# A change to a kernel

A Trainium2 kernel in raw Bass. Each change is traced through the code before it is run; then its result is given, and at the end why.

## The inputs

From the reference program:

~~~python
D_MODEL = 1024
BATCH = 1
SEQ = 256
DEPTH = 1
ATT_PATTERNS = ((128, 1), (512, 4), (2048, 16))
N_ATT_GROUPS = 3
HEADS_PER_GROUP = 4
ATT_HEADS = N_ATT_GROUPS * HEADS_PER_GROUP
HEAD_DIM = 64
ATT_WIDTH = ATT_HEADS * HEAD_DIM
ATT_OUT_WIDTH = HEADS_PER_GROUP * HEAD_DIM
REL_BUCKETS = 32
REL_MAX_DIST = 2048
RWKV_HEADS = 8
RWKV_HEAD_DIM = 64
RWKV_WIDTH = RWKV_HEADS * RWKV_HEAD_DIM
DECAY_LORA = 64
ICLR_LORA = 64
GATE_LORA = 160
RWKV_SHIFT_WIDTH = 3 * RWKV_WIDTH + DECAY_LORA + ICLR_LORA + GATE_LORA
GN_EPS = 64e-5
N_BRANCHES = 2
IN_WIDTH = 3 * ATT_WIDTH + RWKV_SHIFT_WIDTH + N_BRANCHES * D_MODEL
N_EXPERT_GROUPS = 4
EXPERTS_PER_GROUP = 8
N_EXPERTS = N_EXPERT_GROUPS * EXPERTS_PER_GROUP
TOP_K = 2
D_EXPERT = 512
ROW_BLOCK = 256
NORM_EPS = 1e-6
NEG_INF = -1e30
DEPTH_2 = 2
D_MIX = D_MODEL
N_GROUPS = 4
GROUP_WIDTH = D_MIX // N_GROUPS
N_HEADS_GROUP = GROUP_WIDTH // HEAD_DIM
CONF_KERNEL = 31
SHORT_KERNEL = 3
FFN_KERNEL = 3
D_FF = 2816
BLOCK_Q = 128
def setup_inputs(seed=0):
    out = dict(first_inputs(seed))
    for name, value in second_inputs(seed + 1).items():
        if name != "x":
            out[name + "_2"] = value
    return out
def setup_inputs(seed=0):
    import zlib
    import numpy as np
    out = dict(_drawn_inputs(seed))
    spreads = {}
    factors = {'rwkv_ln_b': 3.449, 'b_expert_router': 2.835, 'conf_dw_b_2': 2.773, 'conf_ln_b_2': 6.32}
    for name, (base, spread) in spreads.items():
        noise = np.random.default_rng([zlib.crc32(name.encode()), seed]).standard_normal(out[name].shape)
        drawn = base * np.exp(spread * noise) if base else spread * noise
        out[name] = jnp.asarray(drawn.astype(out[name].dtype))
    for name, factor in factors.items():
        out[name] = (out[name] * factor).astype(out[name].dtype)
    return out
~~~

## The kernel

This version passes the check below. Parts that the changes do not touch are left out, as marked.

~~~python
import math
from contextlib import ExitStack
import numpy as np
import concourse.bass as bass
from concourse import mybir
class Shared:
    pass
ALU = mybir.AluOpType
ACT = mybir.ActivationFunctionType
AX = mybir.AxisListType.X
F32 = mybir.dt.float32
F32R = mybir.dt.float32r
I32 = mybir.dt.int32
P = 128
SEQ = 256
TT = SEQ // P
D = 1024
# ... lines 18 to 21 left out
HEAD = 64
# ... lines 23 to 31 left out
SUB = 64
# ... lines 33 to 37 left out
REC_BANKS = 6
def bucket_of(dist):
    d = np.maximum(dist.astype(np.float32), np.float32(1.0))
    large = 16 + (np.log(d / np.float32(16)) / np.float32(math.log(2048 / 16)) * np.float32(16)).astype(np.int32)
    return np.where(dist < 16, dist, np.minimum(large, 31))
def constants():
    s, t = np.arange(P)[:, None], np.arange(P)[None, :]
    same = s // SUB == t // SUB
    f = {}
    f["ident"] = (s == t)
    f["ones"] = np.ones((P, P))
    f["eps"] = np.full((P, 1), EPS)
    f["pair_ones"] = (s // HEAD == t // HEAD)
    row, col = np.arange(P)[:, None] % SUB, np.arange(SUB)[None, :]
    near = row // LEAF == col // LEAF
    f["beta_mask"] = np.concatenate([near & (row < col), row <= col], axis=1)
# ... lines 54 to 62 stand in the diff
    f["first_pick"] = np.broadcast_to(N_EXP - np.arange(N_EXP)[None, :], (P, N_EXP))
    f["iota"] = np.broadcast_to(np.arange(OVER * SLOTS)[None, :], (P, OVER * SLOTS))
    f["gn_eps"] = np.full((P, 1), GN_EPS)
    swap = np.zeros((P, P))
    for m in range(P):
        r = m % HEAD
        if r < 32:
# ... lines 70 to 73 left out
    inv = (10000.0 ** (-np.arange(0, HEAD, 2, dtype=np.float32) / np.float32(HEAD))).astype(np.float32)
    ang = (np.arange(SEQ, dtype=np.float32)[None, :] * inv[np.arange(P) % 32][:, None]).astype(np.float32)
    f["cos"] = np.cos(ang)
    f["sin"] = np.sin(ang)
    j, i = np.arange(P)[:, None], np.arange(SEQ)[None, :]
    ret = []
    for h in range(4):
        lg = math.log1p(-(2.0 ** (-5.0 - h)))
        ret.append(np.where(i >= j, np.exp(np.where(i >= j, i - j, 0) * lg), 0.0) * HEAD ** -0.5)
    f["retain"] = np.concatenate(ret, axis=1)
    f["past_neg"] = np.where(np.concatenate([j < i, (j < i)[:, 0:P]], axis=1), 0.0, NEG)
    f["down"] = (s >= t)
    at, cols, w = {}, [], 0
    for name, a in f.items():
        at[name] = (w, a.shape[1])
        cols.append(np.asarray(a, np.float32))
        w += a.shape[1]
    return np.ascontiguousarray(np.concatenate(cols, axis=1)), at
def bias_rows():
    out = np.zeros((35, BIAS_W + ATT_HEADS), np.float32)
    u = np.arange(BIAS_W)
    dist = 255 - u
    b = bucket_of(np.maximum(dist, 0))
    for row in range(32):
        out[row, :BIAS_W] = (b == row) & (dist >= 0)
    for g, dil in enumerate(DILATIONS):
        ok = (dist >= 0) & (dist % dil == 0) & (dist // dil <= WINDOW)
        out[32 + g, :BIAS_W] = np.where(ok, 0.0, NEG)
# ... lines 102 to 142 left out
        self.nc, self.at = nc, at
# ... lines 144 to 161 left out
    src = a["w_in"][0].rearrange("(c p) n -> p c n", p=P)[:, :, c0:c0 + 256]
    sp.dma_start(m.w_slots[gate_slot(g)][:, :, :], src).then_inc(m.w_landed[gate_slot(g)], 16)
def gate_tiles(pe, m, first, last):
    for n in range(first, last):
# ... lines 166 to 171 left out
        mm = pe.matmul(m.ps[:, REC_BANKS + j, 0:SEQ], m.w_slots[g % 2][:, k, j * P:(j + 1) * P], m.hT[:, k, :],
# ... lines 173 to 183 left out
def gate_in_parts(pe, m, g):
    pair = m.gate_pairs[g - WHOLE]
    for j in range(2):
        pe.wait_ge(m.gate_taken, 2 * g + j - 1)
        for part, (w, x) in enumerate(((0, m.x_hi), (0, m.x_lo), (1, m.x_hi))):
            if j == 0:
                pe.wait_ge(m.gate_lo if w else m.gate_hi, g - WHOLE + 1)
            for k in range(KC):
                mm = pe.matmul(m.ps[:, REC_BANKS + j, 0:SEQ], pair[:, w, k, j * P:(j + 1) * P], x[:, k, :],
                               start=(part == 0 and k == 0), stop=(part == 2 and k == KC - 1))
        mm.then_inc(m.gate_done, 1)
def take_gates(act, m, first, last):
    for half in range(first, last):
        act.wait_ge(m.gate_done, half + 1)
        g, j = divmod(half, 2)
        act.activation(m.sig[g][:, j, :], m.ps[:, REC_BANKS + j, 0:SEQ], ACT.Sigmoid).then_inc(m.gate_taken, 1)
# ... lines 200 to 205 left out
    src = a[name][0].rearrange("(c p) n -> p c n", p=P)[:, :, c0:c0 + width]
# ... lines 207 to 213 left out
    uses, at = [0] * BANKS, {}
    def use(name, b):
        at[name] = (b, uses[b])
# ... lines 217 to 232 left out
    uses, at = [0] * BANKS, {}
    def use(name, b):
        at[name] = (b, uses[b])
# ... lines 236 to 253 left out
def front_part(nc, m, a):
    UNITS = PROJECT_UNITS
    SPLITS = 2
    with ExitStack() as ctx:
# ... lines 258 to 273 left out
        filled, drained = m.filled, m.drained
# ... lines 275 to 353 left out
        def _(act):
            act.wait_ge(rows_zero, 1)
            n_vec = 0
            def row(name, dst_row, src, c0=0, c1=P):
                act.dma_start(vec_rows[dst_row:dst_row + src.shape[0], c0:c1], src).then_inc(vec_in, 16)
                return 1
            for name in ("norm1_gain", "norm2_gain", "rwkv_a0", "rwkv_k_k", "rwkv_k_a", "rwkv_ln_w", "rwkv_ln_b"):
                n_vec += row(name, VEC[name], a[name][0].rearrange("(c p) -> c p", p=P))
# ... lines 362 to 378 left out
            act.activation(rstd, rstd, ACT.Exp, scale=-0.5).then_inc(rstd_done, 1)
# ... lines 380 to 386 left out
            def att_logs(u):
                b = await_filled(act, ("norm", u))
                act.activation(att_log[:, 2 * u:2 * u + 2, :], m.ps[:, b, :].rearrange("p (c t) -> p c t", c=2),
                               ACT.Ln, bias=m.c("eps"), scale=1.0 / HEAD).then_inc(drained[b], 1)
            def att_rstds(odd):
                x = att_log[:, :, :].rearrange("p (c o) t -> p c o t", o=2)[:, :, odd, :]
                act.activation(x, x, ACT.Exp, scale=-0.5).then_inc(a_rstd, 1)
# ... lines 394 to 449 left out
        def _(pe):
            def free(name):
                b, n = FRONT_AT[name]
                if n:
                    pe.wait_ge(drained[b], n)
                return b
            def half(u, j):
                b = free(("w", u)) if j == 0 else bank(("w", u))
                for part, (w, x) in enumerate(((w_hi, x_hi), (w_hi, x_lo), (w_lo, x_hi))):
                    if j == 0:
                        pe.wait_ge(split_lo if part == 2 else split_hi, u + 1)
                    for k in range(KC):
                        cut = slice(j * P, (j + 1) * P)
# ... lines 463 to 473 left out
            def first_unit():
                banks = [free(("w", 0)), free("w_first")]
                def chunk(part, k):
                    w, x = ((w_hi, x_hi), (w_lo, x_hi), (w_hi, x_lo))[part]
                    for j in range(2):
                        mm = pe.matmul(m.ps[:, banks[j], 0:SEQ], w[:, 0, k, j * P:(j + 1) * P], x[:, k, :],
                                       start=(part == 0 and k == 0), stop=(part == 2 and k == KC - 1))
                        if part == 2 and k == KC - 1:
                            mm.then_inc(filled[banks[j]], 1)
# ... lines 483 to 520 left out
            def scores(p, ends):
                if not ends:
                    pe.wait_ge(a_normed, 6 if p == 0 else 12)
                for j, (t, groups, keys) in enumerate(((0, (0, 1, 2), P), (1, (0, 1), SEQ), (1, (2,), SEQ))):
                    for g in groups:
                        c = 2 * g + p
                        at = (g - groups[0]) * keys
                        for r in range(2):
# ... lines 529 to 532 left out
                            rows = slice(r * HEAD, r * HEAD + HEAD)
# ... lines 534 to 546 left out
            def outputs(p):
# ... lines 548 to 550 left out
                for t in range(2):
                    tiles = [(g, 0, g) for g in range(3)] if t == 0 else [(3 + 2 * g + k, k, g) for g in range(3) for k in range(2)]
                    for n, (tile, k, g) in enumerate(tiles):
                        for r in range(2):
                            col = (4 * g + 2 * p + r) * HEAD
                            mm = pe.matmul(m.ps[r * HEAD:r * HEAD + HEAD, b, t * P:(t + 1) * P], m.v_att[:, k, col:col + HEAD],
# ... lines 557 to 608 left out
        def _(dve):
# ... lines 610 to 666 left out
            def masked(h):
                p, r = divmod(h, 2)
                for t in range(2):
# ... lines 670 to 674 left out
                    for j in ((0,), (1, 2))[t]:
# ... lines 676 to 679 left out
                        dve.scalar_tensor_tensor(
                            prob[:, r, at:at + ng * keys].rearrange("p (g k) -> p g k", g=ng),
                            m.ps[:, b, 0:ng * keys].rearrange("p (g k) -> p g k", g=ng), HEAD ** -0.5,
# ... lines 683 to 738 left out
def recurrence_part(nc, m, a):
    PAIRS = 4
    with ExitStack() as ctx:
# ... lines 742 to 744 left out
        def squares(n, k=1):
            return sb(n, [P, 16, k, SUB])
        w_upto, gate, key, o_raw = (sb(n, [P, 8, P]) for n in ("w_upto", "gate", "key", "o_raw"))
        alpha_rho = sb("alpha_rho", [P, 8, 2, P])
        beta = sb("beta", [P, 8, P])
# ... lines 750 to 753 left out
        rate = sb("rate", [P, 8, P])
# ... lines 755 to 757 left out
        n1_t, n2, n2_t = sq, sq_t, q4
        leaf_t, rho_beta = from_beta[:, :, 0, :], from_beta[:, :, 1, :]
        alpha_kappa, rho_kappa = from_kappa[:, :, 0, :], from_kappa[:, :, 1, :]
        leaf, rest = low[:, :, 0, :], low[:, :, 1, :]
        beta_room, kappa_room, mu_room = sb("beta_z", [P, 16, P]), sb("kappa_z", [P, 16, P]), sb("mu_tok", [P, 16, P])
        def pair(x):
            return x.rearrange("p (c t) -> p c t", c=2)
# ... lines 765 to 771 stand in the diff
        tanh_w = q_room[:, 0:2, :].rearrange("p a b -> p (a b)")
        sig_g = q_room[:, 2:6, :].rearrange("p (c t) n -> p c (t n)", c=2)
        centred_sq, o_scale = beta_room[:, 0:8, :], beta_room[:, 8:16, :]
        bonus = low[:, :, :, :].rearrange("p (h i) k n -> p h (i k n)", h=2)
        bonus_raw, bonus_v = (bonus[:, h, :].rearrange("p (c n) -> p c n", n=P) for h in range(2))
        beta_z = beta_room[:, :, :].rearrange("p (t c f) n -> p t c (f n)", t=TT, c=2)
        kappa_z = kappa_room[:, :, :].rearrange("p (t c f) n -> p t c (f n)", t=TT, c=2)
        q_T = q_room[:, :, :].rearrange("p (t f) n -> p t f n", t=TT)
# ... lines 780 to 782 left out
        mu_tok = mu_room[:, :, :].rearrange("p (t k f) n -> p t k (f n)", t=TT, k=2)
        def mu_of(g):
            return mu_tok[:, g // 2, :, :].rearrange("p k (f r d) -> p k f r d", f=PAIRS, r=2)[:, :, :, g % 2, :]
        def applied(b):
            return m.ps[:, b, :].rearrange("p (f k d) -> p k f d", f=PAIRS, k=2)
# ... lines 788 to 790 left out
            return x.rearrange("p (c t) n -> p c (t n)", t=TT)
        filled, drained = m.filled, m.drained
        ones_set, mixed, lora_act, kk_raw, kk_squared = (
            sem("ones_set"), sem("mixed"), sem("lora_act"), sem("kk_raw"), sem("kk_squared"))
        clamped, rooted, operands, start_x, state_done = (
            sem("clamped"), sem("rooted"), sem("operands"), sem("start_x"), sem("state_done"))
        centred, o_squared, o_rstd, bonus_in = (
# ... lines 798 to 808 stand in the diff
        def low_unit(g):
            return beta_unit(g) + 2
        block = ctx.enter_context(nc.Block())
        @block.gpsimd
        def _(pool):
            pool.memset(tanh_w[:, :], 1.0).then_inc(ones_set, 1)
        @block.sync
        def _(sp):
# ... lines 817 to 819 left out
            for q in (U_Q, U_Q + 1):
                sp.wait_ge(drained[q % REC_BANKS], q // REC_BANKS + 1)
            load_expert_chunk(sp, m, a, 1)
            b = U_STATE[2] % REC_BANKS
            sp.wait_ge(filled[b], U_STATE[2] // REC_BANKS + 1)
# ... lines 825 to 837 left out
        def _(act):
# ... lines 839 to 843 left out
            for t in range(TT):
                act.wait_ge(filled[U_Z + t], 1)
                act.activation(sig_w[:, t, :], m.ps[:, U_Z + t, :], ACT.Sigmoid).then_inc(drained[U_Z + t], 1)
            for f in range(PAIRS):
                b = U_RATE + f // 2
                act.wait_ge(filled[b], 1)
                ins = act.activation(by_chunk(rate[:, :, :])[:, f, :], m.ps[:, b, (f % 2) * SEQ:(f % 2 + 1) * SEQ],
                                     ACT.Sigmoid, bias=m.v("rwkv_a0", f))
                if f % 2:
                    ins.then_inc(drained[b], 1)
            take_gates(act, m, 0, 1)
            act.preload_act_table_set("natural_log_exp_and_others")
# ... lines 856 to 869 stand in the diff
            act.activation(kk_inv, kk_inv, ACT.Exp, scale=-0.5).then_inc(rooted, 1)
            def take(q, dst):
                act.wait_ge(filled[q % REC_BANKS], q // REC_BANKS + 1)
                act.activation(dst, m.ps[:, q % REC_BANKS, :], ACT.Copy).then_inc(drained[q % REC_BANKS], 1)
            def take_step(first, out):
                for g in range(4):
                    q = first + g
                    act.wait_ge(filled[q % REC_BANKS], q // REC_BANKS + 1)
                    act.activation(out[:, 4 * g:4 * g + 4, :], m.ps[:, q % REC_BANKS, 0:256].rearrange("p (i n) -> p i n", i=4),
                                   ACT.Copy).then_inc(drained[q % REC_BANKS], 1)
            def take_applied(first):
                for g in range(4):
                    q = first + g
                    act.wait_ge(filled[q % REC_BANKS], q // REC_BANKS + 1)
                    act.activation(mu_of(g), applied(q % REC_BANKS), ACT.Copy).then_inc(drained[q % REC_BANKS], 1)
            take_gates(act, m, 1, 4)
            for t in range(TT):
                take(U_TOK_V + t, v_tok[:, t, :])
            for t in range(TT):
                take(U_TOK_A + t, mu_tok[:, t, 0, :])
            take_step(U_S0, sq)
            take_step(U_S1, sq_t)
            take_step(U_S2, q4)
            for t in range(TT):
                take(U_BV + t, mu_tok[:, t, 1, :])
            take_step(U_S5, n1)
            take_applied(U_A0)
            take_step(U_S7, n2)
            take_applied(U_AF)
            take_gates(act, m, 4, 6)
            split_gate(act, m, WHOLE)
            for c, cut in enumerate(BLOCKS):
                q = U_O + c
                act.wait_ge(filled[q % REC_BANKS], q // REC_BANKS + 1)
                act.activation(o_raw[:, :, :].rearrange("p (f t) n -> p t f n", t=TT)[:, :, :, cut],
                               m.ps[:, q % REC_BANKS, :].rearrange("p (t f n) -> p t f n", t=TT, f=PAIRS), ACT.Copy
                               ).then_inc(drained[q % REC_BANKS], 1)
# ... lines 907 to 913 left out
            for j in range(2):
                q = U_VAR + j
                act.wait_ge(filled[q % REC_BANKS], q // REC_BANKS + 1)
                act.activation(o_scale[:, 4 * j:4 * j + 4, :], m.ps[:, q % REC_BANKS, :].rearrange("p (c n) -> p c n", c=4),
                               ACT.Ln, bias=m.c("gn_eps"), scale=1.0 / HEAD).then_inc(drained[q % REC_BANKS], 1)
            act.drain()
            for j in range(2):
                act.activation(o_scale[:, 4 * j:4 * j + 4, :], o_scale[:, 4 * j:4 * j + 4, :], ACT.Exp, scale=-0.5
# ... lines 922 to 928 left out
        def _(pe):
            def free(q):
                if q >= REC_BANKS:
                    pe.wait_ge(drained[q % REC_BANKS], q // REC_BANKS)
                return q % REC_BANKS
            def drained_of(q):
                pe.wait_ge(drained[q % REC_BANKS], q // REC_BANKS + 1)
            gate_tiles(pe, m, 0, 12)
            pe.wait_ge(mixed, 3)
            for f in range(PAIRS):
                b = free(U_RATE + f // 2)
# ... lines 940 to 944 left out
            for t in range(TT):
                b = free(U_Z + t)
                pe.matmul(m.ps[:, b, :], tanh_w[:, t * P:(t + 1) * P], m.w_up[:, :], start=True, stop=True
                          ).then_inc(filled[b], 1)
            pe.wait_ge(lora_act, 2)
            for f in range(PAIRS):
                b = free(U_GATE + f // 2)
                for k in range(2):
                    mm = pe.matmul(m.ps[:, b, (f % 2) * SEQ:(f % 2 + 1) * SEQ], m.g_up[:, k, f * P:(f + 1) * P],
                                   sig_g[:, k, :], start=(k == 0), stop=(k == 1))
                if f % 2:
# ... lines 956 to 967 stand in the diff
                pe.matmul(m.ps[:, b, :], m.c("pair_ones"), kk_sq[:, 4 * j:4 * j + 4, :], start=True, stop=True
                          ).then_inc(filled[b], 1)
            gate_tiles(pe, m, 12, 32)
            pe.wait_ge(operands, 4)
            def of_heads(tt, unit, lhs, rhs, width):
                banks = [free(unit(2 * tt + par)) for par in range(2)]
                for f in range(PAIRS):
                    for cut in BLOCKS:
                        for par in range(2):
                            r = slice(par * HEAD, par * HEAD + HEAD)
                            mm = pe.matmul(m.ps[cut, banks[par], f * width:(f + 1) * width], lhs(r, 2 * f + tt, cut),
                                           rhs(r, 2 * f + tt, cut), start=True, stop=True)
                            if f == PAIRS - 1 and cut == BLOCKS[1]:
                                mm.then_inc(filled[banks[par]], 1)
            def alpha(r, c, cut):
                return alpha_rho[r, c, 0, cut]
            def both(r, c, cut):
                return alpha_rho[r, c, :, cut]
            def beta_of(r, c, cut):
                return beta[r, c, cut]
            def kappa_of(r, c, cut):
                return kappa[r, c, cut]
            def turn(first, x):
                for t in range(TT):
                    b = free(first + t)
                    for f in range(PAIRS):
                        mm = pe.transpose(m.ps[:, b, f * P:(f + 1) * P], x(f, t), m.c("ident"))
                    mm.then_inc(filled[b], 1)
            def step(first, lhs, rhs, needs):
                for g in range(4):
# ... lines 998 to 1000 left out
                    for f in range(PAIRS):
                        for cut in BLOCKS:
                            mm = pe.matmul(m.ps[cut, b, f * SUB:(f + 1) * SUB], lhs[cut, 4 * g + f, :], rhs[cut, 4 * g + f, :],
                                           start=True, stop=True)
                    mm.then_inc(filled[b], 1)
            def first_step(first, lhs, rhs):
                for g in range(4):
                    b = free(first + g)
                    pe.wait_ge(start_x, g + 1)
                    for f in range(PAIRS):
                        for cut in BLOCKS:
                            mm = pe.matmul(m.ps[cut, b, f * SUB:(f + 1) * SUB], lhs[cut, 4 * g + f, :], rhs[cut, 4 * g + f, :],
                                           start=True, stop=True)
                    mm.then_inc(filled[b], 1)
            def apply(first, lhs, needs):
                for g in range(4):
# ... lines 1017 to 1019 left out
                    for f in range(PAIRS):
                        h = 2 * f + g % 2
                        for cut in BLOCKS:
                            mm = pe.matmul(m.ps[cut, b, f * P:(f + 1) * P], lhs[cut, 4 * g + f, :],
                                           mu_tok[cut, g // 2, :, h * HEAD:(h + 1) * HEAD], start=True, stop=True)
                    mm.then_inc(filled[b], 1)
            for tt in range(TT):
# ... lines 1027 to 1029 left out
                of_heads(tt, low_unit, alpha, beta_of, SUB)
            turn(U_TOK_V, lambda f, t: m.p_rwkv[:, 8 + f, 1 + t * P:1 + (t + 1) * P])
            gate_tiles(pe, m, 36, 38)
            turn(U_TOK_A, lambda f, t: alpha_rho[:, 2 * f + t, 0, :])
            first_step(U_S0, leaf_t, leaf)
            first_step(U_S1, leaf, leaf_t)
            for tt in range(TT):
                of_heads(tt, lambda g: U_KAPPA + g, kappa_of, both, P)
            step(U_S2, sq_t, sq, (U_S0, U_S1))
            step(U_S3, sq, x_t, (U_S0,))
            for t in range(TT):
                drained_of(U_TOK_V + t)
                for par in range(2):
                    drained_of(U_KAPPA + 2 * t + par)
                b = free(U_BV + t)
                for h in range(8):
                    i = (2 * t + h % 2) * 4 + h // 2
                    for cut in BLOCKS:
                        mm = pe.matmul(m.ps[cut, b, h * HEAD:(h + 1) * HEAD], alpha_kappa[cut, i, :],
                                       v_tok[cut, t, h * HEAD:(h + 1) * HEAD], start=True, stop=True)
                mm.then_inc(filled[b], 1)
            step(U_S4, q4, x_t, (U_S2, U_S3))
            step(U_S5, x_t, rest, (U_S4,))
            step(U_S6, rest, x_t, (U_S4,))
            for t in range(TT):
                drained_of(U_TOK_A + t)
                drained_of(U_BV + t)
            apply(U_A0, x_t, (U_S4,))
            step(U_S7, n1_t, n1, (U_S5, U_S6))
            step(U_S8, n1, n1_t, (U_S5, U_S6))
            turn(U_TOK_B, lambda f, t: beta[:, 2 * f + t, :])
            step(U_S9, n2, n2_t, (U_S7, U_S8))
            gate_tiles(pe, m, 38, 40)
            step(U_S10, n2, g_t, (U_S7, U_S9))
            turn(U_TOK_K, lambda f, t: kappa[:, 2 * f + t, :])
            step(U_S11, n1, g_t, (U_S5, U_S10))
            gate_tiles(pe, m, 40, 42)
            apply(U_AF, g_t, (U_S11, U_A0))
            gate_tiles(pe, m, 42, 48)
            def of_tokens(first, parts):
                banks = [free(first + c) for c in range(2)]
                for t in range(TT):
                    for f in range(PAIRS):
                        for n, (lhs, rhs) in enumerate(parts):
                            for c, cut in enumerate(BLOCKS):
                                for par in range(2):
                                    h, i = 2 * f + par, (2 * t + par) * 4 + f
                                    at = (t * PAIRS + f) * SUB
                                    mm = pe.matmul(m.ps[par * HEAD:par * HEAD + HEAD, banks[c], at:at + SUB],
                                                   lhs[cut, t, h * HEAD:(h + 1) * HEAD], rhs[cut, i, :],
                                                   start=(n == 0), stop=(n == len(parts) - 1))
                                if t == TT - 1 and f == PAIRS - 1 and n == len(parts) - 1:
                                    mm.then_inc(filled[banks[c]], 1)
            def transition(c):
                t, cb = c // 2, c % 2
                b = free(U_G[c - 1])
                for f in range(PAIRS):
# ... lines 1087 to 1089 left out
            def fresh(c):
                t, cb = c // 2, c % 2
                b = free(U_STATE[c])
                for f in range(PAIRS):
# ... lines 1094 to 1098 left out
            def carried(c):
                drained_of(U_G[c - 1])
                b = U_STATE[c] % REC_BANKS
                for f in range(PAIRS):
# ... lines 1103 to 1106 left out
            def from_state(c):
                t, cb = c // 2, c % 2
                b = free(U_FROM[c])
                for f in range(PAIRS):
                    mm = pe.matmul(m.ps[:, b, f * SUB:(f + 1) * SUB], state[:, (c - 1) % 2, f, :],
                                   q_T[:, t, f, cb * SUB:(cb + 1) * SUB], start=True, stop=True)
                mm.then_inc(filled[b], 1)
            for t in range(TT):
                drained_of(U_TOK_B + t)
                drained_of(U_TOK_K + t)
            for g in range(4):
                drained_of(U_AF + g)
            transition(1)
            fresh(0).then_inc(filled[U_STATE[0] % REC_BANKS], 1)
            transition(2)
            of_tokens(U_Q, ((mu_tok[:, :, 0, :], rho_beta),))
            fresh(1)
            carried(1)
            of_tokens(U_O, ((mu_tok[:, :, 1, :], rho_beta), (v_tok, rho_kappa)))
            fresh(2)
            for c in range(2):
                drained_of(U_Q + c)
            from_state(1)
            for j in range(2):
                pe.wait_ge(bonus_in, 4)
                b = free(U_BONUS + j)
# ... lines 1133 to 1140 left out
            drained_of(U_FROM[3])
            for j in range(2):
                b = free(U_MEAN + j)
# ... lines 1144 to 1146 left out
            for j in range(2):
                pe.wait_ge(o_squared, j + 1)
                b = free(U_VAR + j)
# ... lines 1150 to 1155 left out
        def _(dve):
            def await_filled(q):
                dve.wait_ge(filled[q % REC_BANKS], q // REC_BANKS + 1)
                return q % REC_BANKS
# ... lines 1160 to 1167 left out
            for f in range(PAIRS):
                dve.tensor_scalar(by_chunk(kk)[:, f, :], m.p_rwkv[:, 4 + f, 1:SEQ + 1], m.v("rwkv_k_k", f), None,
                                  ALU.mult).then_inc(kk_raw, 1)
            for j in range(2):
                b = await_filled(U_GATE + j)
                dve.tensor_copy(gate[:, 4 * j:4 * j + 4, :], m.ps[:, b, :].rearrange("p (c n) -> p c n", c=4)
                                ).then_inc(drained[b], 1)
            for j in range(2):
                q = U_RATE + j
                dve.wait_ge(drained[q % REC_BANKS], q // REC_BANKS + 1)
            for f in range(PAIRS):
                dve.tensor_scalar(by_chunk(key[:, :, :])[:, f, :], by_chunk(rate[:, :, :])[:, f, :], -1.0,
                                  m.v("rwkv_k_a", f), ALU.add, ALU.mult)
            dve.drain()
            dve.scalar_tensor_tensor(by_chunk(key[:, :, :]), by_chunk(key[:, :, :]), 1.0, rows(4, 8),
                                     ALU.add, ALU.mult)
            for j in range(2):
                b = await_filled(U_KK + j)
# ... lines 1186 to 1204 stand in the diff
            def of(b, w=SUB):
                return m.ps[:, b, 0:4 * w].rearrange("p (i n) -> p i n", i=4)
            def masked(dst, g, b, mask):
                dve.tensor_tensor(dst[:, 4 * g:4 * g + 4, :, :].rearrange("p i k n -> p i (k n)"), of(b, P), wide(mask), ALU.mult
                                  ).then_inc(drained[b], 1)
            for g in range(4):
                i = slice(4 * g, 4 * g + 4)
                masked(from_beta, g, await_filled(beta_unit(g)), "beta_mask")
                b = await_filled(low_unit(g))
                for k, dst in enumerate((leaf, rest)):
                    mask = m.c("low_mask")[:, k * SUB:(k + 1) * SUB].rearrange("p (o n) -> p o n", o=1).to_broadcast([P, 4, SUB])
# ... lines 1216 to 1220 left out
            for g in range(4):
                masked(from_kappa, g, await_filled(U_KAPPA + g), "kappa_mask")
# ... lines 1223 to 1239 left out
            add_step(U_S3, x_t, x_t)
            add_step(U_S4, x_t, x_t)
            copy_step(U_S6, n1_t)
            copy_step(U_S8, n2_t)
            spread(U_TOK_B, beta_z)
            add_step(U_S9, g_t, None)
            add_step(U_S10, g_t, g_t)
            spread(U_TOK_K, kappa_z)
            add_step(U_S11, g_t, g_t)
            for f in range(PAIRS):
# ... lines 1250 to 1252 left out
            def take_transition(c):
                b = await_filled(U_G[c - 1])
# ... lines 1255 to 1258 left out
            def take_state(c):
                t, end = c // 2, (c % 2) * SUB + SUB - 1
                b = await_filled(U_STATE[c])
                for f in range(PAIRS):
                    dve.scalar_tensor_tensor(
                        state[:, c % 2, f, :], m.ps[:, b, f * P:(f + 1) * P], w_upto[:, 2 * f + t, end:end + 1],
# ... lines 1265 to 1267 left out
            def add_from_state(c):
                b = await_filled(U_FROM[c])
                o = o_rows[:, :, c * SUB:(c + 1) * SUB]
                dve.tensor_tensor(o, m.ps[:, b, 0:256].rearrange("p (f n) -> p f n", f=PAIRS), o, ALU.add
# ... lines 1272 to 1275 left out
            for c, cut in enumerate(BLOCKS):
                b = await_filled(U_Q + c)
                rho = alpha_rho[:, :, 1, :].rearrange("p (f t) n -> p t f n", t=TT)[:, :, :, cut]
                dve.tensor_tensor(q_T[:, :, :, cut], m.ps[:, b, :].rearrange("p (t f n) -> p t f n", t=TT, f=PAIRS), rho, ALU.add
# ... lines 1280 to 1282 left out
            for c in range(2):
                q = U_O + c
                dve.wait_ge(drained[q % REC_BANKS], q // REC_BANKS + 1)
# ... lines 1286 to 1288 left out
            for j in range(2):
                b = await_filled(U_BONUS + j)
# ... lines 1291 to 1295 left out
            for j in range(2):
                b = await_filled(U_MEAN + j)
                o = o_raw[:, 4 * j:4 * j + 4, :]
                dve.scalar_tensor_tensor(o, m.ps[:, b, :].rearrange("p (c n) -> p c n", c=4), -1.0 / HEAD, o,
# ... lines 1300 to 1307 left out
            for f in range(PAIRS):
# ... lines 1309 to 1316 left out
def mix_part(nc, m, a, ctx):
# ... lines 1318 to 1332 left out
    filled, drained = m.filled, m.drained
# ... lines 1334 to 1385 left out
    def mix_tensor(pe):
        terms = ((w_hi, 0), (w_hi, 1), (w_lo, 0))
        def tiles(out, i, at, x, x0, chunks, sync=None):
            n = piece_shape(i)[0]
            for p, (w, y) in enumerate(terms):
                pe.wait_ge(split_lo if p == 2 else split_hi, i + 1)
                for k in chunks:
                    if sync:
                        sync(p, k)
                    col = k * piece_shape(i)[1] + at
                    mm = pe.matmul(out, w[:, pair_of(i), col:col + P], x[y][:, x0 + k, :],
# ... lines 1397 to 1409 left out
        for j in range(4):
            if 4 + j >= REC_BANKS:
# ... lines 1412 to 1424 left out
        def first_out(h, p, chunks):
            b, (w, y) = MIX_AT["out", 0, h][0], terms[p]
            pe.wait_ge(split_lo if p == 2 else split_hi, 4)
            for k in chunks:
                pe.wait_ge(gated if p == 1 else rounded, k // 2 + 1)
                col = k * 256 + h * P
                mm = pe.matmul(m.ps[:, b, 0:SEQ], w[:, pair_of(3), col:col + P], (mixed_hi, mixed_lo)[y][:, k, :],
# ... lines 1432 to 1572 left out
class InRows:
    def __init__(self, rows):
        self.rows = rows
    def __getitem__(self, at):
        p, row, cols = at
        return self.rows[row][p, cols]
class InHalves:
# ... lines 1580 to 1582 left out
    def __getitem__(self, at):
        p, row, cols = at
# ... lines 1585 to 1595 left out
    src = a[f"w_expert_{name}"][0, 4 * i + e].rearrange("(p c) n -> p c n", p=P)
# ... lines 1597 to 1603 left out
def moe_part(nc, m, a, out):
    NL = 4 + N_EXP
    FC = D_EXP // P
    with ExitStack() as ctx:
# ... lines 1608 to 1633 left out
        free = m.w_slots[1][:, :, :].rearrange("p c n -> p (c n)")
        x_quad = free[:, 0:D].rearrange("p (c n) -> p c n", c=KC)
        y_quad = free[:, D:2 * D]
        free = m.hT[:, :, :].rearrange("p c n -> p (c n)")
# ... lines 1638 to 1661 left out
        filled, drained = ([sem(f"{n}{b}") for b in range(BANKS)] for n in ("moe_filled", "moe_drained"))
# ... lines 1663 to 1773 left out
        with nc.Block() as block:
# ... lines 1775 to 1907 left out
            def _(act):
# ... lines 1909 to 1921 left out
                act.activation(group_exp[:, :, :], group_exp[:, :, :], ACT.Exp).then_inc(group_out, 1)
                act.wait_ge(ratio_in, 1)
                act.activation(ratio[:, :, :], ratio[:, :, :], ACT.Exp).then_inc(ratio_out, 1)
# ... lines 1925 to 2079 left out
FF = DFF // P
# ... lines 2081 to 2093 left out
    at, uses = {}, [0] * BANKS
    def use(name, b):
        at[name] = (b, uses[b])
# ... lines 2097 to 2134 left out
        src = of_layer("w_in_2")[:, :, c * 256:(c + 1) * 256]
    elif i < PIECE_FFN:
        dst, c = wide, OUT_ROWS[i - PIECE_OUT]
        src = of_layer("w_out_2")[:, c:c + 2, :]
# ... lines 2139 to 2152 left out
        src = a[name][l:l + 1, :].rearrange("o (c p) -> (o c) p", p=P)
# ... lines 2154 to 2156 left out
        src = a[name][l].rearrange("k (c p) -> (k c) p", p=P)
# ... lines 2158 to 2167 left out
        mm = pe.transpose(m.ps[:, b, P + 2 * FF * k:P + 2 * FF * (k + 1)], m.rows2[:, k, :],
                          m.c("ident")[0:2 * FF, 0:2 * FF])
    return mm
def layers_part(nc, m, a, out, ctx):
# ... lines 2172 to 2213 left out
    filled, drained = ([sem(f"{n}{b}") for b in range(BANKS)] for n in ("bank_filled2_", "bank_drained2_"))
# ... lines 2215 to 2220 left out
    S = {n: sem(n) for n in total}
    pads_zero, gain_in, stored = (sem(n) for n in ("pads2_zero", "gain_in", "stored2"))
    def upto(l, unit):
# ... lines 2224 to 2228 left out
    def await_filled(eng, l, name, k=0):
        unit = UNIT[name, k]
        eng.wait_ge(filled[unit[0]], upto(l, unit))
        return unit[0]
    def await_drained(eng, l, name, k=0):
        unit = UNIT[name, k]
        eng.wait_ge(drained[unit[0]], upto(l, unit))
# ... lines 2236 to 2299 left out
    def layers_tensor(pe):
        for l in range(2):
            def free(name, k=0):
                unit = UNIT[name, k]
                if before(l, unit) > 0:
                    pe.wait_ge(drained[unit[0]], before(l, unit))
                return unit[0]
            def turn(name, first):
                banks = [free(name, n) for n in range(4)]
                for _ in range(0 if first > 0 else 3 if l > 0 else 2):
                    pe.matmul(m.ps[:, banks[0], :], m.c("ones"), m.c("iota"), start=True, stop=True)
                for t in range(TT):
# ... lines 2312 to 2316 left out
                    for c in range(KC):
# ... lines 2318 to 2320 left out
                        if t == TT - 1 and c % 2:
                            mm.then_inc(filled[banks[c // 2]], 1)
# ... lines 2323 to 2339 left out
            def entry_product(banks, i, at, h_first):
                s = half_slot(l, i)
                def chunk(part, k):
                    w, x = ((w_hi, x_hi), (w_lo, x_hi), (w_hi, x_lo))[part]
                    for j in range(2):
                        mm = pe.matmul(m.ps[:, banks[j], 0:SEQ], w[:, s, at(k, j):at(k, j) + P], x[:, k, :],
                                       start=(part == 0 and k == 0), stop=(part == 2 and k == KC - 1))
                        if part == 2 and k == KC - 1:
                            mm.then_inc(filled[banks[j]], 1)
# ... lines 2349 to 2389 left out
            def tokens_product(i, banks, x, chunk, first, last, tiles=range(TT)):
                s = half_slot(l, i)
                for t in tiles:
                    for cs in (((0,), (1,)) if last else ((0, 1),)):
# ... lines 2394 to 2402 left out
                        if last:
                            mm.then_inc(filled[banks[2 * t + cs[0]]], 1)
# ... lines 2405 to 2455 left out
            banks = [free("out", n) for n in range(4)]
# ... lines 2457 to 2470 left out
            for q, (kind, n) in enumerate(FFN_ORDER):
# ... lines 2472 to 2478 left out
                if n == 0:
                    banks = [free("down", k) for k in range(4)]
# ... lines 2481 to 2484 left out
    def layers_scalar(act):
        for l in range(2):
            def copy(dst, name, func=ACT.Copy, scale=1.0):
                b = await_filled(act, l, name)
                act.activation(dst, two(m.ps[:, b, :]), func, scale=scale).then_inc(drained[b], 1)
# ... lines 2490 to 2538 left out
            for c in range(KC):
                if c % 2 == 0:
                    b = await_filled(act, l, "turn_mix", c // 2)
                act.activation(x_hi[:, c, :], m.ps[:, b, c % 2 * SEQ:(c % 2 + 1) * SEQ], ACT.Copy,
                               scale=v("norm_mix_pre_2", c)).then_inc(S["h_hi"], 1)
# ... lines 2544 to 2569 left out
            for h in range(4):
                signalled(act, l, "sb_arg", h + 1)
                act.activation(sb_z[:, h, :], sb_z[:, h, :], ACT.Exp).then_inc(S["sb_exp"], 1)
# ... lines 2573 to 2595 left out
            act.activation(ret_rs[:, :, :], ret_rs[:, :, :], ACT.Exp, scale=-0.5).then_inc(S["ret_rooted"], 1)
# ... lines 2597 to 2600 left out
            act.activation(conf_rs[:, :], conf_rs[:, :], ACT.Exp, scale=-0.5).then_inc(S["conf_rooted"], 1)
            split_piece(15)
            signalled(act, l, "conf_normed", 1)
            for c in range(2):
                ins = act.activation(y[:, c, :], conf[:, c, :], ACT.Silu, bias=v("conf_ln_b_2", c),
                                     scale=v("conf_ln_g_2", c))
# ... lines 2607 to 2612 left out
            for c in range(KC):
                if c % 2 == 0:
                    b = await_filled(act, l, "turn_ffn", c // 2)
                act.activation(x_hi[:, c, :], m.ps[:, b, c % 2 * SEQ:(c % 2 + 1) * SEQ], ACT.Copy,
                               scale=v("norm_ffn_pre_2", c)).then_inc(S["h_hi"], 1)
            split_piece(PIECE_FFN + 1)
            split_piece(PIECE_FFN + 2)
            for q, (kind, n) in enumerate(FFN_ORDER):
                if kind == "up":
# ... lines 2622 to 2628 left out
                    for j, (b, at) in enumerate(up_halves(n)):
                        ins = act.activation(ff[:, n % 2, j, :], m.ps[:, b, at:at + SEQ], ACT.Copy,
                                             scale=ff_taps[:, 2, j * FF + n:j * FF + n + 1])
# ... lines 2632 to 2879 left out
        m.ps = ctx.enter_context(nc.psum_tensor("ps", [P, BANKS, 512], F32))
        m.filled = [ctx.enter_context(nc.semaphore(f"bank_filled{b}")) for b in range(BANKS)]
        m.drained = [ctx.enter_context(nc.semaphore(f"bank_drained{b}")) for b in range(BANKS)]
# ... lines 2883 to 2972 left out
~~~

## The check

Each version is built for the chip and then run in the instruction-level simulator with its race detector on. The run must end, and the outputs must be finite and agree with the reference within bounds. A version can fail by a data race, a semaphore race, a deadlock, NaN or inf, wrong values, a read of memory that it has not written, or a refusal by the build. The simulator fills memory that was never written with NaN and refuses most reads of bytes that still belong to an earlier tile.

## Change 1, to the kernel above

~~~diff
--- before.py
+++ after.py
@@ -54,9 +54,9 @@
     f["kappa_mask"] = np.concatenate([row < col, row <= col], axis=1)
     f["low_mask"] = np.concatenate([near & (row > col), ~near & (row > col)], axis=1)
     f["square_ident"] = (row == col)
-    strict, incl = same & (s < t), same & (s <= t)
     decay = -math.exp(-0.5)
-    f["cumulate"] = decay * np.concatenate([incl, strict], axis=1)
+    f["cumulate"] = decay * (row <= col)
+    f["unused"] = np.zeros((P, 3 * SUB))
     f["spare"] = np.zeros((P, 72))
     f["half_rows"] = np.concatenate([s < SUB, s >= SUB], axis=1)
     f["before"] = (s < t)
@@ -765,7 +765,7 @@
         rate_sig = rate[:, :, :].rearrange("p (g f) n -> p g (f n)", g=2)
         m.sig = [sig_first[:, 0, :, :], sig_first[:, 1, :, :], pair(m.w_up[:, :]), pair(m.a_up[:, :]),
                  pair(m.g_up[:, 0, :]), pair(m.g_up[:, 1, :]), pair(rate_sig[:, 0, :]), pair(rate_sig[:, 1, :])]
-        w_before, w_inv = mu_room[:, 0:8, :], mu_room[:, 8:16, :]
+        w_inv = mu_room[:, 8:16, :]
         kk, kk_sq = beta_room[:, 0:8, :], beta_room[:, 8:16, :]
         kk_inv = kappa_room[:, 0:8, :]
         sig_w = kappa_room[:, 8:16, :].rearrange("p (t f) n -> p t (f n)", t=TT)
@@ -798,11 +798,11 @@
             sem("centred"), sem("o_squared"), sem("o_rstd"), sem("bonus_in"))
         m.spent = [ones_set, mixed, lora_act, kk_raw, kk_squared, clamped, rooted, operands, start_x, state_done,
                    centred, o_squared, o_rstd, bonus_in]
-        U_Z, U_RATE, U_GATE, U_CUM, U_KK = 0, 2, 4, 6, 10
-        U_BETA, U_TOK_V, U_TOK_A, U_S0, U_S1, U_KAPPA, U_S2, U_S3, U_BV, U_S4 = 12, 20, 22, 24, 28, 32, 36, 40, 44, 46
-        U_S5, U_S6, U_A0, U_S7, U_S8, U_TOK_B, U_S9, U_S10, U_TOK_K, U_S11 = 50, 54, 58, 62, 66, 70, 72, 76, 80, 82
-        U_AF, U_G, U_Q, U_O, U_BONUS, U_MEAN, U_VAR = 86, (90, 92), 93, 96, 100, 104, 106
-        U_STATE, U_FROM = (91, 95, 98), (None, 99, 102, 103)
+        U_Z, U_RATE, U_GATE, U_CUM, U_KK = 0, 2, 4, 6, 8
+        U_BETA, U_TOK_V, U_TOK_A, U_S0, U_S1, U_KAPPA, U_S2, U_S3, U_BV, U_S4 = 10, 18, 20, 22, 26, 30, 34, 38, 42, 44
+        U_S5, U_S6, U_A0, U_S7, U_S8, U_TOK_B, U_S9, U_S10, U_TOK_K, U_S11 = 48, 52, 56, 60, 64, 68, 70, 74, 78, 80
+        U_AF, U_G, U_Q, U_O, U_BONUS, U_MEAN, U_VAR = 84, (88, 90), 91, 94, 98, 102, 104
+        U_STATE, U_FROM = (89, 93, 96), (None, 97, 100, 101)
         BLOCKS = (slice(0, SUB), slice(SUB, P))
         def beta_unit(g):
             return U_BETA + 4 * (g // 2) + g % 2
@@ -856,14 +856,12 @@
             for f in range(PAIRS):
                 act.wait_ge(kk_raw, f + 1)
                 act.activation(kk_sq[:, 2 * f:2 * f + 2, :], kk[:, 2 * f:2 * f + 2, :], ACT.Square).then_inc(kk_squared, 1)
-            for f in range(PAIRS):
-                q = U_CUM + f
+            for c, cut in enumerate(BLOCKS):
+                q = U_CUM + c
                 act.wait_ge(filled[q % REC_BANKS], q // REC_BANKS + 1)
-                src = m.ps[:, q % REC_BANKS, :].rearrange("p (t k n) -> p t k n", t=TT, k=2)
-                act.activation(w_upto[:, 2 * f:2 * f + 2, :], src[:, :, 0, :], ACT.Exp)
-                act.activation(w_before[:, 2 * f:2 * f + 2, :], src[:, :, 1, :], ACT.Exp)
-                act.activation(w_inv[:, 2 * f:2 * f + 2, :], src[:, :, 0, :], ACT.Exp, scale=-1.0
-                               ).then_inc(drained[q % REC_BANKS], 1)
+                src = m.ps[:, q % REC_BANKS, :].rearrange("p (i n) -> p i n", n=SUB)
+                act.activation(w_inv[:, :, cut], src, ACT.Exp, scale=-1.0)
+                act.activation(w_upto[:, :, cut], src, ACT.Exp).then_inc(drained[q % REC_BANKS], 1)
             act.wait_ge(clamped, 2)
             act.activation(kk_inv, kk_inv, ACT.Ln)
             act.drain()
@@ -956,12 +954,16 @@
                     mm.then_inc(filled[b], 1)
             for t in range(TT):
                 drained_of(U_Z + t)
+            banks = [free(U_CUM + c) for c in range(2)]
             for f in range(PAIRS):
-                b = free(U_CUM + f)
                 for t in range(TT):
-                    mm = pe.matmul(m.ps[:, b, t * 256:(t + 1) * 256], sig_w[:, t, f * P:(f + 1) * P], m.c("cumulate"),
-                                   start=True, stop=True)
-                mm.then_inc(filled[b], 1)
+                    for c, cut in enumerate(BLOCKS):
+                        for par in range(2):
+                            at, h = (2 * f + t) * SUB, (2 * f + par) * HEAD
+                            mm = pe.matmul(m.ps[par * HEAD:(par + 1) * HEAD, banks[c], at:at + SUB], sig_w[cut, t, h:h + HEAD],
+                                           m.c("cumulate")[cut, :], start=True, stop=True)
+                        if f == PAIRS - 1 and t == TT - 1:
+                            mm.then_inc(filled[banks[c]], 1)
             for j in range(2):
                 pe.wait_ge(kk_squared, 2 * j + 2)
                 b = free(U_KK + j)
@@ -1186,19 +1188,20 @@
                 dve.tensor_scalar(kk_inv[:, 4 * j:4 * j + 4, :], m.ps[:, b, :].rearrange("p (c n) -> p c n", c=4),
                                   1e-24, None, ALU.max).then_inc(drained[b], 1)
                 dve.drain().then_inc(clamped, 1)
-            for f in range(PAIRS):
-                q = U_CUM + f
+            for q in (U_CUM, U_CUM + 1):
                 dve.wait_ge(drained[q % REC_BANKS], q // REC_BANKS + 1)
             dve.tensor_tensor(kappa[:, :, :], key[:, :, :], w_inv, ALU.mult).then_inc(operands, 1)
             dve.tensor_tensor(alpha_rho[:, :, 1, :], m.p_rwkv[:, 0:4, 1:SEQ + 1].rearrange("p c (t n) -> p c t n", t=2),
                               w_upto[:, :, :].rearrange("p (c t) n -> p c t n", t=2), ALU.mult).then_inc(operands, 1)
             dve.tensor_tensor(rate[:, :, :], rate[:, :, :], w_inv, ALU.mult)
             dve.wait_ge(rooted, 1)
-            dve.tensor_tensor(kk, kk, kk_inv, ALU.mult)
+            dve.scalar_tensor_tensor(kk, kk, -1.0, kk_inv, ALU.mult, ALU.mult)
             dve.drain()
-            dve.scalar_tensor_tensor(alpha_rho[:, :, 0, :], w_before, -1.0, kk, ALU.mult, ALU.mult
-                                     ).then_inc(operands, 1)
-            dve.tensor_tensor(beta[:, :, :], kk, rate[:, :, :], ALU.mult).then_inc(operands, 1)
+            alpha, kk_neg, upto = (x.rearrange("p i (c n) -> p i c n", c=2) for x in (alpha_rho[:, :, 0, :], kk, w_upto[:, :, :]))
+            dve.tensor_copy(alpha[:, :, :, 0:1], kk_neg[:, :, :, 0:1])
+            dve.tensor_tensor(alpha[:, :, :, 1:SUB], upto[:, :, :, 0:SUB - 1], kk_neg[:, :, :, 1:SUB], ALU.mult
+                              ).then_inc(operands, 1)
+            dve.scalar_tensor_tensor(beta[:, :, :], kk, -1.0, rate[:, :, :], ALU.mult, ALU.mult).then_inc(operands, 1)
             def wide(name, n=4):
                 w = CONST_AT[name][1]
                 return m.c(name).rearrange("p (o n) -> p o n", o=1).to_broadcast([P, n, w])
~~~

### Trace

1. The diff, in order.
   - Constants: "cumulate" shrinks from [128, 256] to [128, 64]; "unused" adds 192 columns.
   - The name `w_before` (mu_room rows 0:8) is removed; `w_inv` keeps rows 8:16.
   - Units: U_CUM now takes 2 instead of 4, and every later unit number drops by 2.
   - ACT: two passes over banks 0 and 1 write `w_inv` and `w_upto`.
   - PE: 32 matmuls of 64 by 64 write banks 0 and 1.
   - DVE: two waits on `drained`; `kk` is negated; alpha comes from a copy and a shifted product; beta carries -1.

2. Constant layout. Old width was 128+128 = 256. New width is 64 + 3*64 = 256, so later offsets stay. `row` is p % 64 with shape (128,1) and `col` is (1,64), so `decay * (row <= col)` is [128,64], with the same triangle in partitions 0:64 and 64:128. `same` remains defined, and no printed line uses `strict` or `incl` afterwards.

3. Unit renumbering. Old 12, 20, 22, 24, 28, 32, 36, 40, 44, 46 become 10, 18, 20, 22, 26, 30, 34, 38, 42, 44. The second row goes 50 to 48 through 82 to 80. AF is 84, G (88, 90), Q 91, O 94, BONUS 98, MEAN 102, VAR 104, STATE (89, 93, 96), FROM 97, 100, 101. Each is exactly 2 lower, so any two of them share a bank exactly when they did before. Only the start needs new pairs: CUM 6, 7 follow Z on banks 0, 1; KK 8, 9 follow RATE on banks 2, 3; BETA 10, 11 follow GATE on 4, 5; 12, 13 follow CUM; 14, 15 follow KK.

4. Can one of those waits be met by another increment? `free(6)` waits drained[0] >= 1, raised by ACT's sigmoid of Z. ACT raises it to 2 at CUM. `free(8)` waits drained[2] >= 1, raised by ACT's rate pass; DVE raises it to 2 at `ALU.max`. `free(10)` waits drained[4] >= 1, raised by DVE's gate copy. `free(12)` waits drained[0] >= 2, and DVE's own later mask raises it to 3. Each refill waits for the preceding drain, so only one increment per bank is pending.

5. Is there a cycle? PE fills CUM before waiting on kk_squared. ACT does its squares, which need only kk_raw, before CUM. DVE issues kk_raw, copies GATE, waits for the rates, builds key, then awaits KK. PE reaches GATE after `lora_act`, then Z's drains, CUM and KK. ACT finishes CUM before it waits on clamped. DVE waits drained[0] and [1] >= 2 after raising clamped. The order is acyclic. Lines 1027 to 1029, issuing the first beta units, are left out; their numbers move with the constants.

6. Last units. VAR ends at 105: banks 0 to 3 see 18 uses and banks 4, 5 see 17, where all six had 18. Does anything later depend on 18? The mix table code starts `uses = [0] * BANKS`, as the recurrence itself starts from count 1 after the front part, so counts restart between parts. The reset itself is in left-out lines; no printed line names a final count.

7. PE shapes, first trip f=0, t=0, c=0, par=0: at=0, h=0; lhsT `sig_w[0:64, 0, 0:64]`, rhs cumulate[0:64, 0:64], output partitions 0:64, bank 0, columns 0:64. Middle trip f=2, t=1, c=1, par=1: at=320, h=320; output partitions 64:128, bank 1, columns 320:384. Last, f=3, t=1: at=448, h=448, columns end at 512, exactly one bank. Channel h+d is chunk f, partition par*64+d, as before.

8. Do two row tiles write one bank? Rows 0:64 always write bank 0, and rows 64:128 always bank 1. The pair sharing a bank differs in column tile with the same row tile, allowed by the Trainium skill's PSUM page. Each product is a single start/stop group, so the bits cleared by a later start matter to no open sum; data is not cleared.

9. The increment sits on par=1 of f=3, t=1, separately per c. The TensorE page says matmuls complete in program order, so par=0 is covered.

10. ACT reads [P,512] as 8 by 64 and writes `[:, :, cut]` of [P,8,128]: i = 2f+t and token cut*64+n, matching at. Both destinations are completely covered after c=0 and c=1. Only the second activation releases the bank, and it follows the first read on the FIFO engine. DVE waits for both banks before reading either.

11. Overwriting: mu_room rows 8:12 receive TOK_A of t=1 later. That turn follows `operands` >= 4, after DVE's last read of w_inv. Rows 0:8 lose their early contents; printed readers of mu_tok come after the takes that write what they read.

12. Values. Old before-decay at n of a 64-token block was exp of the sum through n-1, and 1 at n=0. New alpha at n=0 copies -kk; n=1 uses upto[0]; n=63 uses upto[62]. The `c=2` split restarts at token 64 correctly. Old alpha was -before*kk; the sign agrees. Beta is (-kk)*(-1)*rate, the old value.

13. Is a freshly written operand read too soon? The Vector engine page warns that its pipeline flush does not protect a same-engine read-after-write. The kk write is followed by `dve.drain()`, which also follows the rate write. Alpha's copy and product only read kk, at disjoint destinations 0 and 1:64. The copy has no increment, but the product after it in FIFO order has one, and beta has another; counts are kappa 1, rho 2, alpha 3, beta 4. PE still waits for 4.

14. Does negated kk reach another reader? ACT's square finished before rooted. Later beta_room uses are fresh writes through beta_z, centred_sq and o_scale. No printed reader expects the positive sign. Operands are legal SBUF patterns of at most four dimensions, 63-wide on both inputs and output, starting at partition 0.

15. Forecast: pass. The riskiest new access is the pair of half-array products into shared banks 0 and 1; `banks[c]` tied to `sig_w[cut...]` keeps row tiles apart, and `free(U_CUM + c)` orders reuse. Remaining doubt lies in left-out lines that might use the old cumulate width, `w_before` or final counts.

Verdict before the run: it passes the check (chance of passing: 88 in 100).

### Result

The version passed the check. It also gave the right result on a Trainium2 chip.

## Why change 1 passed

A near version was refused by the build:

~~~text
AssertionError: scalar_tensor_tensor: out lowers to [[2048, 128], [256, 8], [64, 2], [1, 63]], which has 3 free dimensions of more than one element; the compiler back end takes at most two besides the partition dimension (contiguous dimensions merge: slice or rearrange the operand so that they do, or issue one scalar_tensor_tensor per outer index) (the compiler back end: "ScalarTensorTensor instruction requires 2D or 3D inputs")
  line 2973, in kernel: program(nc, aps, out)
  line 2930, in program: recurrence_part(nc, m, a)
  line 1157, in recurrence_part: @block.vector
  line 1202, in _: dve.scalar_tensor_tensor(alpha[:, :, :, 1:SUB], upto[:, :, :, 0:SUB - 1], -1.0, kk_tok[:, :, :, 1:SUB],
~~~

From that version to this one:

~~~diff
--- before.py
+++ after.py
@@ -1196,11 +1196,11 @@
             dve.tensor_tensor(rate[:, :, :], rate[:, :, :], w_inv, ALU.mult)
             dve.wait_ge(rooted, 1)
-            dve.tensor_tensor(kk, kk, kk_inv, ALU.mult)
+            dve.scalar_tensor_tensor(kk, kk, -1.0, kk_inv, ALU.mult, ALU.mult)
             dve.drain()
-            alpha, kk_tok, upto = (x.rearrange("p i (c n) -> p i c n", c=2) for x in (alpha_rho[:, :, 0, :], kk, w_upto[:, :, :]))
-            dve.tensor_scalar(alpha[:, :, :, 0:1], kk_tok[:, :, :, 0:1], -1.0, None, ALU.mult)
-            dve.scalar_tensor_tensor(alpha[:, :, :, 1:SUB], upto[:, :, :, 0:SUB - 1], -1.0, kk_tok[:, :, :, 1:SUB],
-                                     ALU.mult, ALU.mult).then_inc(operands, 1)
-            dve.tensor_tensor(beta[:, :, :], kk, rate[:, :, :], ALU.mult).then_inc(operands, 1)
+            alpha, kk_neg, upto = (x.rearrange("p i (c n) -> p i c n", c=2) for x in (alpha_rho[:, :, 0, :], kk, w_upto[:, :, :]))
+            dve.tensor_copy(alpha[:, :, :, 0:1], kk_neg[:, :, :, 0:1])
+            dve.tensor_tensor(alpha[:, :, :, 1:SUB], upto[:, :, :, 0:SUB - 1], kk_neg[:, :, :, 1:SUB], ALU.mult
+                              ).then_inc(operands, 1)
+            dve.scalar_tensor_tensor(beta[:, :, :], kk, -1.0, rate[:, :, :], ALU.mult, ALU.mult).then_inc(operands, 1)
             def wide(name, n=4):
                 w = CONST_AT[name][1]
~~~

The easiest place to break was the shifted alpha product. `alpha[:, :, :, 1:SUB]` leaves three free dimensions, [256, 8], [64, 2], [1, 63], because the 63-wide slice cannot merge across the two blocks, and the blocks cannot merge across rows that lie 256 elements apart in `alpha_rho`.

The near version issued it as `dve.scalar_tensor_tensor(... -1.0, ...)`. The message gives the rule: that instruction takes at most two free dimensions besides the partition. The build refused it.

This version moves the sign into `dve.scalar_tensor_tensor(kk, kk, -1.0, kk_inv, ...)`. Those are whole, contiguous rows that merge. The shifted product becomes a plain `dve.tensor_tensor`, and the build accepted the three free dimensions of its output. Beta's `scalar_tensor_tensor` also has whole-row operands, and its -1.0 cancels the negated `kk`.

The values hold by the code. Column 0 of each block copies -kk, since the old exclusive decay there was exp(0) = 1. Column n takes `upto` at n-1, and `c=2` restarts at token 64.

On the matmul side, `banks[c]` with `sig_w[cut, ...]` sends rows 0:64 to bank 0 and rows 64:128 to bank 1. The PSUM page of the Trainium skill makes row tiles sharing a bank the hazard. `dve.drain()` stands between the `kk` write and its readers. The chip run also gave the right result.

The trace in hindsight. The forecast was right. Steps 7, 8, 12 and 13 carried it: bank per row tile, the shifted values with their sign, and the drain.



Step 14 is thin at the point that mattered. It calls the operands "legal SBUF patterns of at most four dimensions" without testing the limit of each instruction. The same pattern was refused for `scalar_tensor_tensor` and accepted for `tensor_tensor`, so the choice of instruction decided it.

Steps 5, 6 and 15 left doubts on unprinted lines: the first beta units, the reset of counts, and uses of the old `cumulate` width or `w_before`. The pass shows that none of them broke the checked run.

To carry over. When a sign or shift is folded into a vector operation on a sliced, non-merging view, count the free dimensions left after merging against the limit of that particular instruction; `scalar_tensor_tensor` takes two, while this `tensor_tensor` was accepted with three.
